# A change to a kernel

A Trainium2 kernel in Tile. Each change is traced through the code before it is run; then its result is given, and at the end why.

## The inputs

From the reference program:

~~~python
D_MODEL = 2048
BATCH = 1
SEQ = 512
DEPTH = 2
DEC_BATCH = 8
DEC_SEQ = 4
PAST_LEN = 512
PAGE_SIZE = 128
DH = 128
H_A = D_MODEL // (2 * DH)
HKV = 2
GRP = H_A // HKV
L_CMP = 32
D_CMP = 16
CMP_R = L_CMP // D_CMP
CMP_HID = 2 * DH
L_SEL = 64
N_TOP = 16
WINDOW = 512
Q_BLOCK = 64
N_KV_SLOTS = 4
H_B = 4
DK_B = D_MODEL // (4 * H_B)
DV_B = D_MODEL // (2 * H_B)
GLA_LR = 16
GLA_GATE_NORM = 16.0
DK_C = 128
H_C = D_MODEL // DK_C
DV_C = D_MODEL // H_C
REC_CHUNK = 16
N_A_LAYERS = (DEPTH + 1) // 2
N_C_LAYERS = DEPTH // 2
EPS = 1e-6
FORCE_SCORE = 1e9
A_SIZES = (H_A * DH, 6 * HKV * DH, 3 * H_A, H_A * DH, H_B * DK_B, H_B * DK_B, H_B * DV_B, GLA_LR, H_B * DV_B)
C_SIZES = (H_C * DK_C, H_C * DK_C, H_C * DV_C, H_C * DV_C)
kernel_name = 'nsa_gla_hgrn2_hybrid_step'
~~~

The reference program's inputs, by name, type and shape:

~~~text
x_prompt: float32 [1, 512, 2048]
x_sample: float32 [8, 4, 2048]
cache_kv: float32 [1, 40, 128, 4, 2, 128]
cache_win: float32 [1, 8, 512, 2, 2, 128]
state_gla: float32 [1, 8, 4, 128, 256]
state_hgrn: float32 [1, 8, 16, 128, 128]
page_table: int32 [8, 4]
a_norm: float32 [1, 2048]
a_w_in: float32 [1, 2048, 6696]
a_gla_w2: float32 [1, 16, 512]
a_gla_b: float32 [1, 512]
a_gla_gn: float32 [1, 256]
a_cmp_pe: float32 [1, 2, 32, 128]
a_cmp_w1: float32 [1, 2, 4096, 256]
a_cmp_b1: float32 [1, 2, 256]
a_cmp_w2: float32 [1, 2, 256, 128]
a_w_out: float32 [1, 2048, 2048]
c_norm: float32 [1, 2048]
c_w_in: float32 [1, 2048, 8192]
c_lb_logits: float32 [2, 2048]
c_gn: float32 [1, 128]
c_w_out: float32 [1, 2048, 2048]
final_norm: float32 [2048]
~~~

## The kernel

This version passes the check below. Parts that the changes do not touch are left out, as marked.

~~~python
from contextlib import ExitStack
import numpy as np
import concourse.bacc as _bacc
import concourse.bass as bass
import concourse.tile as _tile
from concourse import mybir
from concourse._compat import with_exitstack
from concourse.bass_utils import run_bass_kernel_spmd as _run
from concourse.masks import make_identity
F32 = mybir.dt.float32
F32R = mybir.dt.float32r
I32 = mybir.dt.int32
U32 = mybir.dt.uint32
AF = mybir.ActivationFunctionType
ALU = mybir.AluOpType
AX = mybir.AxisListType
P = 128
D = 2048
KT = D // P
TP = 512
NB = 8
NS = 4
TS = NB * NS
T = TP + TS
TH = T // 2
EPS = 1e-6
NEG = -1e30
QSC = 128.0 ** -0.5
OFF_Q, OFF_KV, OFF_G, OFF_ZA, OFF_QB, OFF_KB, OFF_VB, OFF_LR, OFF_ZB = (
    0, 1024, 2560, 2584, 3608, 4120, 4632, 5656, 5672)
NC2 = 324
HEAP = 55
RGRAN = 17
NBANK = 4
NRAW = 3
ZLAG = 3
PAGES = 9
DECODE_AFTER = 7
class Block:
    def __init__(self, load, nraw, width, products, evac, needs=None):
        self.load, self.nraw, self.width = load, nraw, width
        self.products, self.evac, self.needs = products, evac, needs
        self.ps, self.pre = None, None
        self.now = False
class Lane:
    def __init__(self):
        self.tasks, self.when = [], 0.0
    @property
    def wake(self):
        return self.when() if callable(self.when) else self.when
LAT = 200.0
SQGAP = 900.0
COST = {"V": (62.0, 1.05), "A": (100.0, 0.84), "G": (110.0, 2.2), "S": (50.0, 0.0)}
FAST = {"tensor_scalar", "tensor_scalar_max", "memset"}
class Engine:
    def __init__(self, kern, real, key):
        self.kern, self.real, self.key = kern, real, key
    def __getattr__(self, op):
        f = getattr(self.real, op)
        def call(*args, **kw):
            self.kern.account(self.key, op, args, kw)
            return f(*args, **kw)
        return call
class Chip:
    def __init__(self, kern, nc):
        self.real, self.tensor = nc, nc.tensor
        self.vector, self.scalar = Engine(kern, nc.vector, "V"), Engine(kern, nc.scalar, "A")
        self.gpsimd, self.sync = Engine(kern, nc.gpsimd, "G"), Engine(kern, nc.sync, "S")
class Kern:
    def __init__(self, ctx, tc, a, o):
        self.ctx, self.tc = ctx, tc
        self.nc = Chip(self, tc.nc)
        self.a, self.o = a, o
        self.clk = 0.0
        self.et = {"V": 0.0, "A": 0.0, "G": 0.0, "S": 0.0, "dma": 0.0}
        self.rdy, self.last = {}, {}
        self.ring, self.held = {"s": [], "gm": []}, {}
        self.lanes, self.order = {}, []
        self.flags = set()
        self.uid = 0
        self.R = None
    def nm(self, s):
        self.uid += 1
        return f"{s}{self.uid}"
    def g(self, s="g", shape=None, dt=F32):
        return self.heap.tile(shape or [P, T], dt, name=self.nm(s), tag="g", bufs=HEAP)
    def r(self, s="r", shape=None, dt=F32):
        return self.R.tile(shape or [P, T], dt, name=self.nm(s), tag="r", bufs=RGRAN)
    def sm(self, s, shape, bufs=3, dt=F32):
        return self.small.tile(shape, dt, name=self.nm(s), tag=s, bufs=bufs)
    def const(self, s, shape, dt=F32):
        return self.cst.tile(shape, dt, name=s, tag=s, bufs=1)
    def psum_tile(self, tag, shape, bufs):
        t = self.psum.tile(shape, F32, name=self.nm(tag), tag=tag, bufs=bufs)
        self.last[t.name] = self.psum_free(tag, 1, bufs)
        self.ring[tag].append(t.name)
        return t
    def psum_free(self, tag, n, bufs):
        times = sorted((float("inf") if x in self.held else self.last[x] for x in self.ring[tag]), reverse=True)
        return times[bufs - n] + LAT if len(times) > bufs - n else 0.0
    def bank(self, reads=1):
        t = self.psum_tile("s", [P, 512], NBANK)
        self.held[t.name] = reads
        return t
    def account(self, eng, op, args, kw):
        aps = [x for x in list(args) + list(kw.values()) if hasattr(x, "tensor") and hasattr(x, "shape")]
        if not aps or op in ("value_load", "preload_act_table_set"):
            return
        outs = [x for x in (kw.get("out", args[0] if args else None), kw.get("accum_out")) if x is not None]
        names = {x.name for x in outs}
        start = max([self.et[eng]] + [self.rdy.get(x.name, 0.0) + LAT for x in aps if x.name not in names]
                    + [max(self.rdy.get(x, 0.0), self.last.get(x, 0.0)) + LAT for x in names])
        n = 1
# ... lines 114 to 118 left out
        if op == "dma_start":
            self.et[eng] = start + (1040.0 if eng == "G" else 60.0)
            self.et["dma"] = max(self.et["dma"], start) + n * outs[0].shape[0] * 4 / 300.0
            end = self.et["dma"] + 1900.0
        else:
            fix, per = COST[eng]
            if eng == "V" and op in FAST:
                per = 0.55
            if op == "reciprocal":
                per = 6.8
            end = self.et[eng] = start + fix + per * n
        for x in aps:
            self.last[x.name] = max(self.last.get(x.name, 0.0), end)
            if x.name in self.held and x.name not in names:
                self.held[x.name] -= 1
                if not self.held[x.name]:
                    del self.held[x.name]
        for x in names:
            self.rdy[x] = end
    def pe(self, cost, out, ins):
        start = max([self.clk] + [self.rdy.get(x.name, 0.0) + LAT for x in ins])
        w = self.last.get(out.name, 0.0)
        if w > start:
            start = w + LAT
        self.clk = start + cost
        for x in ins:
            self.last[x.name] = max(self.last.get(x.name, 0.0), self.clk)
        self.last[out.name] = self.rdy[out.name] = self.clk
    def at(self, *tiles, d=0.0, banks=0):
        t = max([self.rdy.get(x.name, 0.0) + LAT + d for x in tiles] + [0.0])
        return (lambda: max(t, self.psum_free("s", banks, NBANK))) if banks else t
    def later(self, ns):
        return self.clk + ns
    def mm(self, out, lhsT, rhs, start=True, stop=True, **kw):
        n = 1
        for d in rhs.shape[1:]:
            n *= d
        m = 1
        for d in lhsT.shape[1:]:
            m *= d
        if "tile_position" in kw:
            cost = (26.0 + 0.42 * n) if m <= 32 else (0.33 * n if n > 128 else 88.0)
        elif lhsT.dtype == F32R:
            cost = max(109.0, 0.4453 * n + 4.0)
        else:
            cost = 2 * max(111.0 if m > 32 else 37.0, n / 1.2 + 2.0)
        self.pe(cost, out, (lhsT, rhs))
        return self.nc.tensor.matmul(out, lhsT, rhs, start=start, stop=stop, **kw)
    def tr(self, out, in_, ident, **kw):
        self.pe(55.0 if in_.shape[0] <= 32 else 109.0, out, (in_,))
        return self.nc.tensor.transpose(out, in_, ident, **kw)
    def cp(self, out, in_):
        n = 1
        for d in out.shape[1:]:
            n *= d
        if max(self.et["A"], 0) + COST["A"][0] + COST["A"][1] * n <= self.et["V"] + COST["V"][0] + COST["V"][1] * n:
            return self.nc.scalar.copy(out, in_)
        return self.nc.vector.tensor_copy(out, in_)
    def scale(self, out, x, w):
        n = x.shape[-1]
        if self.et["A"] + COST["A"][0] + COST["A"][1] * n <= self.et["V"] + COST["V"][0] + 0.55 * n:
            return self.nc.scalar.activation(out, x, AF.Copy, scale=w)
        return self.nc.vector.tensor_scalar(out, x, w, None, op0=ALU.mult)
    def tt(self, out, x, y, op):
        return self.nc.vector.tensor_tensor(out, x, y, op=op)
    def put(self, lane, *tasks):
        if lane not in self.lanes:
            self.lanes[lane] = Lane()
        self.lanes[lane].tasks.extend(tasks)
    def spawn(self, task):
        self.put(self.nm("t"), task)
    def store(self, dst, src, flag=None):
        def task():
            yield self.at(src)
            self.nc.sync.dma_start(dst, src)
            self.flags.add(flag)
        self.spawn(task())
    def wait(self, *flags):
        while not self.flags.issuperset(flags):
            yield self.later(300.0)
    def step(self, key):
        lane = self.lanes[key]
        try:
            w = next(lane.tasks[0])
            lane.when = self.clk if w is None else w
        except StopIteration:
            lane.tasks.pop(0)
            if not lane.tasks:
                del self.lanes[key]
    def pump(self):
        go = True
        while go:
            go = False
            for key in list(self.lanes):
                if key in self.lanes and self.lanes[key].wake <= self.clk:
                    self.step(key)
                    go = True
    def force(self, done):
        turns = 0
        while not done():
            turns += 1
            if not self.lanes or turns > 40000:
                raise RuntimeError("nothing left to run")
            key = min(self.lanes, key=lambda k: self.lanes[k].wake)
            t = self.lanes[key].wake
            if t == float("inf"):
                raise RuntimeError("no bank is ever free")
            self.clk = max(self.clk, t)
            self.step(key)
    def until(self, *flags):
        self.force(lambda: self.flags.issuperset(flags))
    def drain(self):
        self.force(lambda: not self.lanes)
    def stream(self, blocks, pieces):
# ... lines 233 to 239 left out
        def load():
            while state["raw"] < min(state["free"] + NRAW, len(raws)):
                b, i = raws[state["raw"]]
                t = self.wp.tile([P, 1024], F32, name=self.nm("wr"), tag="wr", bufs=NRAW)
                b.load(i, t)
                raw_t[(b, i)] = t
                state["raw"] += 1
        def split_to(n):
            while state["split"] < min(n, len(pieces)):
# ... lines 249 to 251 left out
                hi = self.wp.tile([P, 512], F32R, name=self.nm("wh"), tag="wh", bufs=4)
                lo = self.wp.tile([P, 512], F32R, name=self.nm("wl"), tag="wl", bufs=4)
# ... lines 254 to 289 left out
        def load(i, t):
            k0 = order[8 * i]
            src = w[k0 * P:(k0 + 8) * P, c0:c0 + M].rearrange("(k p) c -> p k c", p=P)
            nc.sync.dma_start(t[:, :8 * M].rearrange("p (k c) -> p k c", k=8), src)
# ... lines 294 to 308 left out
    def sigmoid_of(self, x, e):
        nc = self.nc
        yield self.at(x)
        nc.vector.tensor_scalar_max(e, x, -40.0)
        yield self.at(e)
        nc.scalar.activation(e, e, AF.Exp, scale=-1.0)
        nc.scalar.activation(e, e, AF.Ln, bias=1.0)
        nc.scalar.activation(e, e, AF.Exp, scale=-1.0)
        yield self.at(e)
    def v2(self, t):
        return t[:, :T].rearrange("p (h n) -> p h n", h=2)
    def evac_scaled(self, name, done=None, scale=None):
        def evac(ps):
            t = self.g(name)
            if scale is None:
                self.nc.vector.tensor_tensor(self.v2(t), ps[:, :, :TH], self.v2(self.rstd), op=ALU.mult)
            else:
                self.nc.vector.scalar_tensor_tensor(self.v2(t), ps[:, :, :TH], scale, self.v2(self.rstd),
                                                    op0=ALU.mult, op1=ALU.mult)
            done(t)
        return evac
# ... lines 330 to 434 left out
        self.ptab = self.const("ptab", [1, 32], I32)
# ... lines 436 to 439 left out
    def constants1(self):
        ps = self.bank()
        self.tr(ps[:, :16], self.rows0, self.ident[:16, :16])
        self.nc.vector.tensor_copy(self.w_a, ps[:, :16])
        ps = self.bank()
        for k in range(24):
            self.mm(ps[:, :P], self.onesr, self.onesr)
        self.nc.vector.tensor_copy(self.sm("warm", [P, 1], bufs=1), ps[:, 0:1])
# ... lines 448 to 451 left out
        yield self.at(self.rows, banks=1)
# ... lines 453 to 455 left out
        yield self.at(self.pes, banks=1)
# ... lines 457 to 478 left out
        yield self.at(banks=1)
# ... lines 480 to 485 left out
        yield self.at(banks=1)
# ... lines 487 to 494 left out
        self.gw2 = self.g("gw2", [P, 512])[:16]
        nc.sync.dma_start(self.gw2, a["a_gla_w2"][0])
        self.cw2 = self.g("cw2", [P, 2, 2, P])
# ... lines 498 to 501 left out
    def win_task(self):
        yield from self.wait("rstd2")
        for b in range(NB):
            yield self.later(30000.0)
            self.nc.gpsimd.dma_start(self.o["win_sample"][0, b, 0:508].rearrange("t s h d -> t (s h d)"),
                                     self.a["cache_win"][0, b, 4:512].rearrange("t s h d -> t (s h d)"))
    def load_x(self, c):
        nc, a = self.nc, self.a
        for i in range(5):
            t = (self.r if c < 3 else self.g)("xt", [P, 512])
            s = slice(c * 512, (c + 1) * 512)
            if i < 4:
                nc.sync.dma_start(t, a["x_prompt"][0, i * P:(i + 1) * P, s])
            else:
                nc.sync.dma_start(t[:TS], a["x_sample"].rearrange("b t d -> (b t) d")[:, s])
            self.xt[(c, i)] = t
# ... lines 518 to 522 left out
        def squares(c, xt):
            junk = self.g("junk", [P, 512])
            for i in range(5):
                n = P if i < 4 else TS
                nc.scalar.activation(junk[:n], xt[i][:n], AF.Square, accum_out=ss[:n, i, c:c + 1])
                yield self.later(SQGAP)
            self.sqn += 1
# ... lines 530 to 572 left out
        yield self.at(dg, banks=2)
# ... lines 574 to 580 left out
    def split_x(self, kt, x, w):
        nc = self.nc
        hi, lo = self.g("xh", dt=F32R), self.g("xl", dt=F32R)
        nc.scalar.activation(hi, x, AF.Copy, scale=w)
        nc.vector.scalar_tensor_tensor(lo, x, w, hi.bitcast(F32), op0=ALU.mult, op1=ALU.subtract)
        return hi, lo
    def together(self, gens, width):
        gens, live = list(gens), []
# ... lines 589 to 603 left out
    def thrice(self, t):
        x = self.sm("thr", [P, 3 * TS], bufs=2)
        self.nc.vector.tensor_copy(x.rearrange("p (a b) -> p a b", a=3), t[:, TP:T].unsqueeze(1).to_broadcast([P, 3, TS]))
        return x
    def recurrence(self, q, k, la, vT, s0, out_p, out_s, gn, done):
        nc, ident = self.nc, self.ident
        nv = len(vT)
        V = float(P * nv)
# ... lines 612 to 624 left out
        def local():
            nonlocal d
            yield self.at(d)
            qh = self.r("qh")
            nc.scalar.activation(qh, d, AF.Exp)
            nc.scalar.activation(d, d, AF.Exp, scale=-1.0)
            yield self.at(qh)
            self.tt(qh, qh, q, ALU.mult)
            yield self.at(d)
            self.tt(d, d, k, ALU.mult)
            fac[1] = (d, qh)
            d = None
        def blocks32():
            return [(c, g, slice(32 * g, 32 * g + 32), c * P + 32 * g) for c in range(4) for g in range(4)]
# ... lines 639 to 678 left out
        def middle():
            d, e = self.r("lv"), self.R.tile([P, 16, 48], F32, name=self.nm("lq"), tag="lq", bufs=1)
# ... lines 681 to 697 left out
        def products():
            yield self.at(self.qz, *[t for ts in fac.values() for t in ts], *[t for ts in S0 for t in ts], banks=2)
            A, B = self.bank(reads=7), self.bank(reads=4)
# ... lines 701 to 754 left out
        def entering():
            qe = self.r("qe")
            passed["qe"] = qe
            yield self.at(b)
            nc.scalar.activation(qe, b, AF.Exp)
            yield self.at(qe)
            self.tt(qe, qe, q, ALU.mult)
            for s in range(2):
                nc.vector.tensor_copy(self.qz[:, :, s, 4 * s:4 * s + 4],
                                      qe[:, TP + 16 * s:TP + 16 * s + 16].rearrange("p (j t) -> p j t", t=NS))
# ... lines 765 to 863 left out
        yield self.at(sql, banks=2)
# ... lines 865 to 877 left out
    def silu_of(self, z, e):
        yield from self.sigmoid_of(z, e)
        self.tt(e, e, z, ALU.mult)
    def gate_out(self, z, getter, setter):
        e = self.g("e")
        yield from self.silu_of(z, e)
        while getter() is None:
            yield self.later(500.0)
        y = getter()
        yield self.at(y, e)
        self.tt(y, y, e, ALU.mult)
        setter(y)
    def gates_task(self):
        nc = self.nc
        gl = self.gl
        e = self.g("ge")
        yield from self.sigmoid_of(gl[32:64, :], e[32:64, :])
        self.gt = self.const("gt", [P, 4, 32])
        self.gts = self.const("gts", [TS, 32])
        yield self.at(e, banks=1)
# ... lines 898 to 901 left out
        yield self.at(banks=1)
# ... lines 903 to 917 left out
    def gla_task(self, h, t):
        nc = self.nc
        yield from self.wait("consts")
        x = self.r("gx")
        yield self.at(self.gw2, self.gl, banks=2)
        for hf in range(2):
            ps = self.bank()
            s = slice(hf * TH, (hf + 1) * TH)
            self.mm(ps[:, :TH], self.gw2[:, h * P:(h + 1) * P], self.gl[0:16, s])
            nc.vector.tensor_scalar(x[:, s], ps[:, :TH], self.gla_b[:, h:h + 1], None, op0=ALU.add)
        la = self.r("la")
# ... lines 929 to 937 left out
        def done(ys):
            self.ob[2 * h], self.ob[2 * h + 1] = ys
        def s0(j, hf):
            return a["state_gla"][0, 4 * hf:4 * hf + 4, h, :, j * P:(j + 1) * P].rearrange("b k v -> k b v")
        def out_s(j, hf):
            return o["gla_sample"][0, 4 * hf:4 * hf + 4, h, :, j * P:(j + 1) * P].rearrange("b k v -> k b v")
        def out_p(j):
            return o["gla_prompt"][0, 0, h, :, j * P:(j + 1) * P]
        yield from self.recurrence(t["q"], t["k"], la, [t["v0"], t["v1"]], s0, out_p, out_s, self.gla_gn, done)
        self.flags.add(f"gla{h}")
    def kv_out(self, n, t):
        nc, o = self.nc, self.o
        yield self.at(t, banks=1)
        ps = self.bank()
        for c in range(4):
            self.tr(ps[:, c * P:(c + 1) * P], t[:, c * P:(c + 1) * P], self.ident)
        r = self.g("vtok", [P, 4, P])
        yield self.at(ps)
        self.cp(r, ps.rearrange("p (c d) -> p c d", c=4))
# ... lines 957 to 961 left out
        yield self.at(banks=1)
        ps = self.bank()
        self.tr(ps[:TS, :P], t[:, TP:T], self.ident)
        if n >= 8:
            s = self.snw[:, n - 8, :]
        elif n >= 6:
            s = self.snk[:, n - 6, :]
        else:
            s = self.sm("snt", [TS, P], bufs=2)
        nc.vector.tensor_copy(s, ps[:TS, :P])
        if n < 8:
            self.store(o["kv_rows_sample"][0].rearrange("b t s h d -> (b t) (s h d)")[:, n * P:(n + 1) * P], s)
        if n in (6, 7, 10, 11):
            self.vtok[n] = r
        self.kvdone += 1
        if self.kvdone == 12:
            yield self.at(self.snw)
            for b in range(NB):
                nc.sync.dma_start(o["win_sample"][0, b, 508:512].rearrange("t s h d -> t (s h d)"),
                                  self.snw[b * NS:(b + 1) * NS].rearrange("p n d -> p (n d)"))
        self.flags.add(f"kv{n}")
    def cache_tile(self, alloc, slot, b, half, eng=None):
        eng = eng or self.nc.sync
        t = alloc("pg", [P, 2, 256])
        rows = self.a["cache_kv"][0].rearrange("n p s h d -> n p s (h d)")
        for k in range(2):
            i = b * 4 + half * 2 + k
            page = eng.value_load(self.ptab[0:1, i:i + 1], min_val=0, max_val=39)
            self.et["S"] += 400.0
            eng.dma_start(t[:, k, :], rows[bass.ds(page, 1), :, slot, :].rearrange("o p c -> (o p) c"))
        return t
    def cmp_fetch(self, ph, slot):
        for b in (4 * ph, 4 * ph + 1):
            if (ph, slot) not in self.cmpf:
                self.cmpt[(slot, b)] = [self.cache_tile(self.g, slot, b, hf) for hf in range(2)]
        self.cmpf.add((ph, slot))
    def cmp_prep(self, ph, slot, nxt=None):
        nc = self.nc
        yield from self.wait("peT")
        hi = self.R.tile([P, 16, NC2], F32R, name=self.nm("ch"), tag="ch", bufs=1)
        lo = self.R.tile([P, 16, NC2], F32R, name=self.nm("cl"), tag="cl", bufs=1)
        self.cmpd[(ph, slot)] = (hi, lo)
        seqs = list(range(4 * ph, 4 * ph + 4))
        tiles = self.cmpt
        self.cmp_fetch(ph, slot)
        def put(src, col, n):
            d = hi[:, :, col:col + n]
            nc.scalar.copy(d, src)
            nc.vector.tensor_tensor(lo[:, :, col:col + n], src, d.bitcast(F32), op=ALU.subtract)
        def one(n, b, h):
            t = tiles[(slot, b)]
            yield self.at(*t, banks=1)
            ps = self.bank(reads=2)
            for pg in range(4):
                self.tr(ps[:, pg * P:(pg + 1) * P], t[pg // 2][:, pg % 2, h * P:(h + 1) * P], self.ident)
            yield self.at(ps)
            put(ps.rearrange("p (n q) -> p q n", q=16), (n * 2 + h) * 32, 32)
# ... lines 1019 to 1022 left out
        for n, b in enumerate(seqs):
            yield from self.together([one(n, b, h) for h in range(2)], 2)
            del tiles[(slot, b)]
            if n < 2:
                tiles[(slot, b + 2)] = [self.cache_tile(self.g, slot, b + 2, hf) for hf in range(2)]
        if ph == 1:
            for h in range(2):
                yield from self.wait(f"kv{slot * 2 + h}")
                put(self.kT[slot * 2 + h][:, :TP].rearrange("p (n q) -> p q n", q=16), 256 + h * 32, 32)
        if nxt:
            self.cmp_fetch(*nxt)
        self.flags.add(f"cmp{ph}{slot}")
    def cmp_block(self, ph, slot):
        nc, a = self.nc, self.a
        NP = 256 if ph == 0 else 320
        N = NP + 2
        w1 = a["a_cmp_w1"][0, slot]
        def load(i, t):
            nc.sync.dma_start(t.rearrange("p (q e) -> p q e", q=4),
                              w1[i * 512:(i + 1) * 512, :].rearrange("(q p) e -> p q e", p=P))
        def products(n, hi, lo, ps):
            ch, cl = self.cmpd[(ph, slot)]
            for q in range(2):
                rp = 2 * n + q
                r, p = rp // 16, rp % 16
                xh, xl = ch[:, p, r:r + N], cl[:, p, r:r + N]
                for hh in range(2):
                    c = slice(q * 256 + hh * P, q * 256 + (hh + 1) * P)
                    for lw, rx, f, l in ((hi, xh, rp == 0, False), (hi, xl, False, False), (lo, xh, False, rp == 31)):
                        self.mm(ps[:, hh, :N], lw[:, c], rx, start=f, stop=l)
                self.pump()
        def evac(ps):
            xs = []
            bt = self.sm("cb", [P, 2], bufs=2)
            for hh in range(2):
                nc.vector.tensor_tensor(bt[:, hh:hh + 1], ps[:, hh, NP:NP + 1],
                                        self.cmp_b1[:, slot * 2 + hh:slot * 2 + hh + 1], op=ALU.add)
                x = self.g("cx")
                nc.vector.tensor_scalar(x[:, :NP], ps[:, hh, :NP], bt[:, hh:hh + 1], None, op0=ALU.add)
                xs.append(x)
            self.put("cmp_post", self.cmp_post(ph, slot, NP, xs))
        return Block(load, 8, 512, products, evac, [f"cmp{ph}{slot}"])
    def cmp_post(self, ph, slot, NP, xs):
        nc = self.nc
        gs = []
        for x in xs:
# ... lines 1069 to 1082 left out
            del u
        yield self.at(*gs, self.cw2, banks=1)
        ps = self.bank(reads=1 + ph if slot == 0 else 1 + 4 * ph)
        if slot == 0:
            for hh in range(2):
                self.mm(ps[:, :NP], self.cw2[:, 0, hh, :], gs[hh], start=(hh == 0), stop=(hh == 1))
            nc.vector.tensor_copy(self.kcs[:, ph * 256:(ph + 1) * 256], ps[:, :256])
            if ph == 1:
                nc.vector.tensor_copy(self.kcp, ps[:, 256:320])
        else:
            for k in range(2 + 2 * ph):
                c0, m = (k * P, P) if k < 2 else (256 + 32 * (k - 2), 32)
                for hh in range(2):
                    self.mm(ps[:m, k * P:(k + 1) * P], gs[hh][:, c0:c0 + m], self.cw2[:, 1, hh, :],
                            start=(hh == 0), stop=(hh == 1))
            nc.vector.tensor_copy(self.vc[:, 2 * ph:2 * ph + 2, :], ps[:, :256].rearrange("p (k d) -> p k d", k=2))
# ... lines 1099 to 1102 left out
    def weigh(self, sums, gate):
        nc = self.nc
        w = self.sm("wgh", [P, 1], bufs=6)
        nc.vector.reciprocal(w, sums)
        nc.vector.tensor_tensor(w, w, gate, op=ALU.mult)
        return w
    def prompt_cmp(self, h):
# ... lines 1110 to 1113 left out
        yield self.at(q, banks=1)
        S = self.bank()
# ... lines 1116 to 1120 left out
        yield self.at(st, banks=1)
        S = self.bank()
# ... lines 1123 to 1140 left out
        yield self.at(pc, banks=1)
# ... lines 1142 to 1149 left out
        if h % 4 == 0:
# ... lines 1151 to 1154 left out
            for kind in range(2):
                k = self.kT[(4, 8)[kind] + g]
                yield self.at(k)
                hi, lo = self.r("kh", dt=F32R), self.r("kl", dt=F32R)
# ... lines 1159 to 1165 left out
    def prompt_tile(self, h, i, pct):
# ... lines 1167 to 1170 left out
        W = (i + 1) * P
        pt = {}
        khl = self.khl
        if i:
            yield self.at(q)
            qs = self.R.tile([P, 2, P], F32R, name=self.nm("qs"), tag="qs", bufs=2)
# ... lines 1177 to 1179 left out
        def side(kind):
            yield self.at(*([khl[kind][1], qs] if i else [q]), banks=1)
            S = self.bank(reads=2)
            if i:
                hi, lo = khl[kind]
                for x, k in ((0, hi), (1, hi), (0, lo)):
                    self.mm(S[:, :W], qs[:, x], k[:, :W], start=(k is hi and x == 0), stop=(k is lo))
            else:
                self.mm(S[:, :W], q[:, s], self.kT[(4, 8)[kind] + g][:, :W])
            yield self.at(S)
            nc.vector.tensor_tensor(S[:, s], S[:, s], self.causal, op=ALU.add)
# ... lines 1191 to 1209 left out
        yield self.at(pt[0], pt[1], pct, banks=1)
        O = self.bank()
        self.mm(O[:, :P], self.vcp[:, g, :], pct[:, i, :], stop=False)
        for kind in range(2):
            v = self.vtok[(6, 10)[kind] + g]
            for j in range(i + 1):
                self.mm(O[:, :P], v[:, j, :], pt[kind][:, j, :], start=False, stop=(kind == 1 and j == i))
        yield self.at(O)
        self.cp(q[:, s], O[:, :P])
        self.pcount[h] += 1
        if self.pcount[h] == 4:
            self.flags.add(f"pu{h}")
    def decode(self):
        nc, ident, a = self.nc, self.ident, self.a
        yield from self.wait("ratt", "gates", "kv10", "kv11", "kvc00", "kvc01", "kvc10", "kvc11")
        yield from self.wait(*[f"pu{h}" for h in range(DECODE_AFTER + 1)])
        self.khl = None
        yield self.at(self.qd)
        self.odec = self.g("odec", [P, 256])
        orow = self.r("orow", [P, 2, P])
        items = [(0, 0), (1, 0), (0, 1), (1, 1)]
        feed = []
        for gr, kind in items:
            bs = range(4 * gr, 4 * gr + 4)
            feed += [(kind, 0, b, hf) for b in bs for hf in range(2)] + [(kind, 1, b, hf) for hf in range(2) for b in bs]
        pages = {}
        def fetch():
            while feed and len(pages) < PAGES:
                kind, sl, b, hf = key = feed.pop(0)
                if kind == 0:
                    t = self.cache_tile(self.r, 2 + sl, b, hf)
                else:
                    t = self.r("pw", [P, 2, 256])
                    src = a["cache_win"][0, b, hf * 256:(hf + 1) * 256, sl].rearrange("(k p) h d -> p k (h d)", p=P)
                    nc.sync.dma_start(t, src)
                pages[key] = t
        fetch()
        pn = self.sm("pn", [P, 2, 2, 32], bufs=1)
        yield self.at(banks=1)
        S = self.bank()
        for gr in range(2):
            for kind in range(2):
                for b in range(4 * gr, 4 * gr + 4):
                    rows = slice(32 * (b % 4), 32 * (b % 4) + 32)
                    c = (gr * 2 + kind) * 32
                    for g in range(2):
                        self.mm(S[rows, c:c + 32], self.qd[:, g, b, :], self.kT[(4, 8)[kind] + g][:, TP:T], start=(g == 0),
                                stop=(g == 1), tile_position=(0, 32 * (b % 4)))
        yield self.at(S)
        nc.vector.tensor_tensor(pn, S[:, :P].rearrange("p (a k c) -> p a k c", a=2, k=2),
                                self.newneg.unsqueeze(2).to_broadcast([P, 2, 2, 32]), op=ALU.add)
        for gr in range(2):
            yield self.at(banks=1)
            S = self.bank(reads=2)
            for bl in range(4):
                b = 4 * gr + bl
                for g in range(2):
                    self.mm(S[32 * bl:32 * bl + 32, :32], self.qd[:, g, b, :],
                            self.kcs[:, (b * 2 + g) * 32:(b * 2 + g + 1) * 32], start=(g == 0), stop=(g == 1),
                            tile_position=(0, 32 * bl))
            yield self.at(S)
            p = self.sm("pdc", [P, 32], bufs=1)
            nc.vector.memset(p, 0.0)
            nm = self.sm("dnm", [P, 1], bufs=2)
            nc.vector.tensor_reduce(nm, S[:, 0:31], axis=AX.X, op=ALU.max, negate=True)
            yield self.at(nm)
            sm = self.sm("dsm", [P, 1], bufs=2)
            nc.scalar.activation(p[:, 0:31], S[:, 0:31], AF.Exp, bias=nm, accum_out=sm)
            yield self.at(p)
            w = self.weigh(sm, self.gr[gr][:, 0:1])
            p4 = self.r("pd4", [P, 4, 32])
            nc.vector.tensor_scalar(p4, p.unsqueeze(1).to_broadcast([P, 4, 32]), w, None, op0=ALU.mult)
            yield self.at(p4, banks=1)
# ... lines 1283 to 1290 left out
            O = self.bank()
# ... lines 1292 to 1296 left out
        for gr, kind in items:
            bs = list(range(4 * gr, 4 * gr + 4))
            yield self.at(banks=1)
            S = self.bank(reads=2)
            def scores(b, g, t):
                rows = slice(32 * (b % 4), 32 * (b % 4) + 32)
                self.mm(S[rows, :], self.qd[:, g, b, :], t[:, :TP], start=(g == 0), stop=(g == 1),
                        tile_position=(0, 32 * (b % 4)))
            for g in range(2):
                kct = []
                for b in bs:
                    ts = [pages[(kind, 0, b, hf)] for hf in range(2)]
                    yield self.at(*ts, banks=1)
                    ps = self.bank()
# ... lines 1311 to 1316 left out
                    if g:
                        del ts
                        for hf in range(2):
                            del pages[(kind, 0, b, hf)]
                        fetch()
                yield self.at(*kct)
                for b, t in zip(bs, kct):
# ... lines 1324 to 1356 left out
            new = self.snk if kind == 0 else self.snw[:, 2:4]
            yield self.at(pt, ptn, *[pages[(kind, 1, b, 0)] for b in bs], banks=1)
            O = self.bank(reads=2)
            for pg in range(4):
                if pg == 2:
                    for b in bs:
                        del pages[(kind, 1, b, 0)]
                    fetch()
                    yield self.at(*[pages[(kind, 1, b, 1)] for b in bs])
                for b in bs:
                    rc = slice(32 * (b % 4), 32 * (b % 4) + 32)
                    self.mm(O[rc, :256], pt[:, pg, rc], pages[(kind, 1, b, pg // 2)][:, pg % 2, :], start=(pg == 0), stop=False,
                            tile_position=(0, 32 * (b % 4)))
            for b in bs:
                del pages[(kind, 1, b, 1)]
                rc = slice(32 * (b % 4), 32 * (b % 4) + 32)
                self.mm(O[rc, :256], ptn[:, rc], new.rearrange("p g d -> p (g d)"), start=False, stop=True,
                        tile_position=(0, 32 * (b % 4)))
            fetch()
            yield self.at(O)
            od = orow[:, gr, :]
# ... lines 1378 to 1383 left out
        yield self.at(orow, banks=1)
# ... lines 1385 to 1390 left out
        def out(h):
            by = lambda t: t.rearrange("p (b t) -> p b t", t=NS)
            b4 = self.odec.rearrange("p (b g r t) -> p b g r t", b=NB, g=2, r=4)[:, :, h // 4, h % 4, :]
            yield from self.wait(f"za{h}")
            yield self.at(self.q[h])
            nc.vector.tensor_tensor(by(self.q[h][:, TP:T]), b4, by(self.zs[:, h, :]), op=ALU.mult)
            self.O[h] = self.q[h]
        for h in range(8):
            self.spawn(out(h))
    def close_r(self):
        if self.R is not None:
            self.R.release()
            self.R = None
    def open_r(self, name):
        self.att = None
        self.close_r()
        self.R = self.tc.alloc_tile_pool(name=name, bufs=1, reuse_waits="tile")
    def open_rec(self, name):
        self.open_r(name)
        self.att = (self.r("attT", [P, 4, P]), self.sm("attD", [P, 4, 32], bufs=1), self.sm("ats", [P, TS], bufs=1))
        self.vs = [self.sm("vs", [P, P], bufs=2) for _ in range(2)]
        self.v3 = [self.sm("v3", [P, P], bufs=2, dt=F32R) for _ in range(2)]
        self.kes = self.sm("kes", [P, P], bufs=1, dt=F32R)
        for t in (*self.att, *self.vs):
            self.nc.gpsimd.memset(t, 0.0)
        for t in (*self.v3, self.kes):
            self.nc.gpsimd.memset(t.bitcast(F32), 0.0)
        self.turn = 0
    def call(self, fn):
        def task():
            fn()
            yield
        return task()
    def parts(self, kt, load, alloc, *flags):
        nc = self.nc
        if load is not None:
            yield from self.wait(f"spill{kt}")
            o = self.g("ob")
            nc.sync.dma_start(o, load)
            yield from self.wait(*flags)
        else:
            yield from self.wait(*flags)
            while self.O[kt] is None:
                yield self.later(300.0)
            o = self.O[kt]
        yield self.at(o)
        hi, lo = alloc("oh", dt=F32R), alloc("ol", dt=F32R)
        nc.scalar.copy(hi, o)
        yield self.at(hi)
# ... lines 1440 to 1443 left out
    def out_blocks(self, w, order, res, w_next, final, ahead):
# ... lines 1445 to 1447 left out
        rts = {}
        def fetch(m):
            if m < KT and m not in rts:
                t = self.g("rt")
                nc.sync.dma_start(t, res[m])
                rts[m] = t
        def make(m):
            def evac(ps):
                x = rts.pop(m)
                fetch(m + 2)
                nc.vector.tensor_tensor(self.v2(x), ps[:, :, :TH], self.v2(x), op=ALU.add)
                self.spawn(post(x))
            def post(x):
                yield self.at(x)
                if not final:
                    nc.sync.dma_start(self.x1res[m], x)
                    self.xhl[m] = self.split_x(m, x, w_next[:, m:m + 1])
# ... lines 1465 to 1476 left out
            b = self.gemm_block(w, (m * P, P), lambda kt: self.ohl[kt], evac, order, ahead=ahead if m == 0 else None)
            if final and m == KT - 1:
                self.by_halves(b, rts, lambda kt: self.ohl[kt], order)
            if m == 0:
                def pre():
                    fetch(0)
                    fetch(1)
                b.pre = pre
            return b
        return [make(m) for m in range(KT)]
    def norm_task(self):
        nc = self.nc
        acc = self.acc
        rstd = self.g("rstd")
        for h in range(2):
            yield self.at(acc, banks=1)
            ps = self.bank()
            self.mm(ps[:, :TH], self.ones, acc[:, h * TH:(h + 1) * TH])
            nc.scalar.activation(rstd[:, h * TH:(h + 1) * TH], ps[:, :TH], AF.Ln, scale=1.0 / D, bias=self.epsc)
        nc.scalar.activation(rstd, rstd, AF.Exp, scale=-0.5)
        self.rstd = rstd
        self.flags.add("rstd2")
    def y_block(self, m, x, part=None):
        nc = self.nc
        if m == 0:
            self.open_r("rout")
            self.yrow = self.R.tile([P, 4, D], F32, name=self.nm("yrow"), tag="yrow", bufs=1)
# ... lines 1504 to 1506 left out
        yield self.at(x, banks=1)
# ... lines 1508 to 1512 left out
        if c1 == 4:
            yield self.at(banks=1)
            ps = self.bank()
            self.tr(ps[:TS, :P], x[:, TP:T], self.ident)
            if m // 4 not in self.ysm:
                self.ysm[m // 4] = self.g("ys", [P, 4, P])
            nc.scalar.copy(self.ysm[m // 4][:TS, m % 4, :], ps[:TS, :P])
    def by_halves(self, b, rts, xhl, order):
# ... lines 1521 to 1523 left out
        def half(n, hi, lo, ps, part):
            t0, t1 = parts[part]
            for q in range(4):
                xh, xl = xhl(order[4 * n + q])
                w = slice(q * P, (q + 1) * P)
                first, last = (n == 0 and q == 0), (n == 3 and q == 3)
                for lw, rx, f, l in ((hi, xh, first, False), (hi, xl, False, False), (lo, xh, False, last)):
                    self.mm(ps[:, part, :t1 - t0], lw[:, w], rx[:, t0:t1], start=f, stop=l)
                self.pump()
        def done(part, ps):
            x = rts[KT - 1]
            t0, t1 = parts[part]
            s = slice(t0, t1)
            nc.vector.tensor_tensor(x[:, s], ps[:, part, :t1 - t0], x[:, s], op=ALU.add)
            yield self.at(x)
            sq = self.g("sq")
            nc.scalar.activation(sq[:, s], x[:, s], AF.Square)
            yield self.at(sq)
            nc.vector.tensor_tensor(self.acc[:, s], self.acc[:, s], sq[:, s], op=ALU.add)
            yield from self.y_block(KT - 1, x, part)
            yield from self.finish(part)
        def products(n, hi, lo, ps):
            kept.append((hi, lo))
            half(n, hi, lo, ps, 0)
            if n == 3:
                self.spawn(done(0, ps))
                for k, (h, l) in enumerate(kept):
                    half(k, h, l, ps, 1)
        b.products, b.evac = products, lambda ps: self.spawn(done(1, ps))
    def layer_a(self):
        nc, a, o = self.nc, self.a, self.o
        w = a["a_w_in"][0]
        xhl = lambda kt: self.xhl[kt]
        self.kT, self.vtok, self.q = {}, {}, [None] * 8
        self.ob, self.O, self.ohl = [None] * 8, [None] * 16, [None] * 16
        self.cmpd, self.cmpt, self.cmpf, self.kvdone = {}, {}, set(), 0
        self.kcp = self.const("kcp", [P, 64])
        self.vcp = self.const("vcp", [P, 2, P])
        self.snk = self.const("snk", [TS, 2, P])
        self.snw = self.const("snw", [TS, 4, P])
        blocks = []
        def gb(c0, name, done, scale=None, needs=None):
            ready = (lambda kt: self.until(f"xk{kt}")) if len(blocks) < 2 else None
            b = self.gemm_block(w, (c0, P), xhl, self.evac_scaled(name, done, scale), needs=needs, ready=ready)
            blocks.append(b)
            return b
        def gl_load(i, t):
            nc.gpsimd.memset(t[:, :512], 0.0)
            v = t[:, :512].rearrange("p (k c) -> p k c", k=8)
            rows = w[i * 1024:(i + 1) * 1024, :]
            nc.gpsimd.dma_start(v[:, :, 0:16], rows[:, OFF_LR:OFF_LR + 16].rearrange("(k p) c -> p k c", p=P))
            nc.gpsimd.dma_start(v[:, :, 32:56], rows[:, OFF_G:OFF_G + 24].rearrange("(k p) c -> p k c", p=P))
        def gl_evac(ps):
            self.until("rstd")
            self.gl = self.g("gl")
            nc.vector.tensor_tensor(self.v2(self.gl)[:64], ps[:64, :, :TH], self.v2(self.rstd)[:64], op=ALU.mult)
            self.spawn(self.gates_task())
        def kv_block(n, needs=None):
            def done(x):
                if n in (0, 1, 2, 3, 4, 5, 8, 9):
                    self.kT[n] = x
                self.put("kv", self.kv_out(n, x))
            return gb(OFF_KV + n * P, "kv", done, needs=needs)
        def early(b):
            def evac(ps):
                t = self.g("kv")
                self.cp(self.v2(t), ps[:, :, :TH])
                self.spawn(scaled(t))
            def scaled(t):
                yield from self.wait("rstd")
                yield self.at(self.rstd, t)
                nc.vector.tensor_tensor(t, t, self.rstd, op=ALU.mult)
                b.late(t)
            b.evac = evac
        def cmp_one(ph, slot, nxt):
            b = self.cmp_block(ph, slot)
            ev = b.evac
            def evac(ps):
                ev(ps)
                if nxt:
                    self.put("H", self.cmp_prep(*nxt, {(0, 1): (1, 0), (1, 0): (1, 1)}.get(nxt)))
                else:
                    for n in range(4):
                        del self.kT[n]
                    self.put("H", self.call(lambda: self.open_rec("rgla")), *self.gla_wait)
                    self.gla_wait = None
            b.evac = evac
            blocks.append(b)
        self.gla_wait = []
        def gla_blocks(h, t, keys, needs=None):
            def got(key):
                def done(x):
                    t[key] = x
                    if key == "v1":
                        task = self.gla_task(h, t)
                        if self.gla_wait is None:
                            self.put("H", task)
                        else:
                            self.gla_wait.append(task)
                return done
            for key in keys:
                off = {"q": OFF_QB + h * P, "k": OFF_KB + h * P, "v0": OFF_VB + 2 * h * P,
                       "v1": OFF_VB + (2 * h + 1) * P}[key]
                gb(off, "g" + key, got(key), scale=QSC if key == "q" else None, needs=needs)
        def q_block(h):
            def done(x):
                if h == 0:
                    def ratt():
                        self.open_r("ratt")
                        self.flags.add("ratt")
                    self.put("H", self.call(ratt))
                self.q[h] = x
                self.put("P", self.prompt_cmp(h))
                if h == 7:
                    self.put("D", self.call(fill_qd), self.decode())
            gb(OFF_Q + h * P, "q", done, scale=QSC, needs=["gla3"] if h == 0 else None)
        def fill_qd():
            self.zs = self.g("zs", [P, 8, TS])
            self.qd = self.r("qd", [P, 2, NB, 32])
            nc.gpsimd.memset(self.qd, 0.0)
            for h in range(8):
                nc.vector.tensor_copy(self.qd[:, h // 4, :, h * 4:h * 4 + 4],
                                      self.q[h][:, TP:T].rearrange("p (b t) -> p b t", t=NS))
        def zb_block(j, needs=None):
            def done(z):
                def setter(y):
                    self.store(self.spill[8 + j], y, f"spill{8 + j}")
                self.spawn(self.gate_out(z, lambda: self.ob[j], setter))
            gb(OFF_ZB + j * P, "z", done, needs=needs)
        def za_block(j):
            def gate(z):
                e = self.g("e")
                yield from self.silu_of(z, e)
                yield self.at(e)
                nc.vector.tensor_copy(self.zs[:, j, :], e[:, TP:T])
                yield from self.wait(f"pu{j}")
                yield self.at(self.q[j])
                self.tt(self.q[j][:, :TP], self.q[j][:, :TP], e[:, :TP], ALU.mult)
                self.flags.add(f"za{j}")
            gb(OFF_ZA + j * P, "z", lambda z: self.spawn(gate(z))).now = j == 7
        heads = [{}, {}, {}, {}]
        for n in range(4):
            b = kv_block(n)
            if n < 4:
                b.late = (lambda n: lambda t: (self.kT.__setitem__(n, t), self.put("kv", self.kv_out(n, t))))(n)
                early(b)
        gl = self.gemm_block(w, (0, 64), xhl, gl_evac)
        gl.load = gl_load
        blocks.append(gl)
        cmp_one(0, 0, (0, 1))
        gla_blocks(0, heads[0], ("q", "k"))
# ... lines 1675 to 1696 left out
        def load0(i, t):
            self.load_x(0 if i == 0 else 2)
            x0(i, t)
            if i == 0:
                self.small_loads()
        def load1(i, t):
            x1(i, t)
            self.load_x(1 if i == 0 else 3)
# ... lines 1705 to 1731 left out
        def done(ys):
            self.oc[h] = ys[0]
        def s0(j, hf):
            return a["state_hgrn"][0, 4 * hf:4 * hf + 4, h].rearrange("b k v -> k b v")
        def out_s(j, hf):
            return o["hgrn_sample"][0, 4 * hf:4 * hf + 4, h].rearrange("b k v -> k b v")
        def out_p(j):
            return o["hgrn_prompt"][0, 0, h]
        yield from self.recurrence(q, k, r, [t["i"]], s0, out_p, out_s, self.c_gn, done)
        self.flags.add(f"hg{h}")
    def layer_c(self):
# ... lines 1743 to 1746 left out
        def gb(c0, name, done, needs=None):
            blocks.append(self.gemm_block(w, (c0, P), xhl, self.evac_scaled(name, done), needs=needs))
        def z_done(kt):
            def done(z):
                def setter(y):
                    self.O[kt] = y
                self.spawn(self.gate_out(z, lambda: self.oc[kt], setter))
            return done
        for h in range(16):
            t = {}
            def got(key, t=t, h=h):
                def done(x):
                    t[key] = x
                    if key == "i":
                        self.put("H", self.hgrn_task(h, t))
                return done
# ... lines 1763 to 1770 left out
        def evac0(ps):
            self.open_rec("rhg")
            self.O, self.oc = [None] * 16, [None] * 16
            self.until("rstd2")
            ev0(ps)
        blocks[0].evac = evac0
        return blocks
    def program(self):
        nc, a, o, tc, ctx = self.nc, self.a, self.o, self.tc, self.ctx
        self.cst = ctx.enter_context(tc.tile_pool(name="cst", bufs=1))
        self.small = ctx.enter_context(tc.tile_pool(name="small", bufs=1))
        self.wp = ctx.enter_context(tc.tile_pool(name="wp", bufs=1))
        self.heap = ctx.enter_context(tc.tile_pool(name="heap", bufs=1))
        self.psum = ctx.enter_context(tc.tile_pool(name="psum", bufs=1, space=bass.MemoryType.PSUM))
        self.dram = ctx.enter_context(tc.tile_pool(name="dscr", bufs=1, space=bass.MemoryType.DRAM))
        self.xres = [self.dram.tile([P, T], F32, name=f"xres{k}", tag=f"xres{k}", bufs=1) for k in range(KT)]
        self.x1res = [self.dram.tile([P, T], F32, name=f"x1res{k}", tag=f"x1res{k}", bufs=1) for k in range(KT)]
        spill = [self.dram.tile([P, T], F32, name=f"spill{k}", tag=f"spill{k}", bufs=1) for k in range(KT)]
# ... lines 1789 to 1800 left out
        def parts_a():
            gens = []
            for n, kt in enumerate(order_a):
                fl = [] if n < 4 else ["xfree"]
                if kt >= 8:
                    gens.append(self.parts(kt, self.spill[kt], self.g, *fl))
                else:
                    gens.append(self.parts(kt, None, lambda s, dt=F32: self.r(s, dt=dt), "rmid"))
            return self.together(gens, 3)
        def to_rmid():
            yield from self.wait("attention", "xfree")
            self.open_r("rmid")
            self.flags.add("rmid")
        def start_parts():
            self.put("O", parts_a())
            self.put("M", to_rmid())
        blocks[-2].pre = start_parts
        def ahead_a(n, order):
            if n == 0:
                self.flags.add("xfree")
            self.until(*[f"ao{kt}" for kt in order[4 * n:4 * n + 4]])
        out_a = self.out_blocks(a["a_w_out"][0], order_a, self.xres, self.w_c, False, ahead_a)
        def parts_c():
            gens = [self.parts(kt, None, self.g, *([] if kt < 4 else ["xfree2"])) for kt in range(16)]
            return self.together(gens, 3)
        def ahead_c(n, order):
            if n == 0:
                self.flags.add("xfree2")
                self.ysm = {}
            self.until(*[f"co{kt}" for kt in order[4 * n:4 * n + 4]])
        out_c = self.out_blocks(a["c_w_out"][0], list(range(16)), self.x1res, None, True, ahead_c)
        layer_c = self.layer_c()
        def start_parts_c():
            self.phase, self.ohl = "c", [None] * KT
            self.put("O", parts_c())
# ... lines 1836 to 1846 left out
        yield self.at(self.acc, banks=1)
# ... lines 1848 to 1875 left out
def kernel_body(ctx: ExitStack, tc, ins, outs):
    ctx.enter_context(tc.manual_schedule())
    Kern(ctx, tc, ins, outs).program()
_INS = ("x_prompt", "x_sample", "cache_kv", "cache_win", "state_gla", "state_hgrn", "page_table", "a_norm", "a_w_in",
        "a_gla_w2", "a_gla_b", "a_gla_gn", "a_cmp_pe", "a_cmp_w1", "a_cmp_b1", "a_cmp_w2", "a_w_out", "c_norm", "c_w_in",
        "c_lb_logits", "c_gn", "c_w_out", "final_norm")
_OUTS = {
# ... lines 1883 to 1888 left out
def build(shapes):
    nc = _bacc.Bacc("TRN2", target_bir_lowering=False, num_devices=1)
    ins = {n: nc.dram_tensor(f"in_{n}_dram", s, d, kind="ExternalInput").ap() for n, (s, d) in shapes.items()}
    outs = {n: nc.dram_tensor(f"out_{i}_dram", s, F32, kind="ExternalOutput").ap()
            for i, (n, s) in enumerate(_OUTS.items())}
    with _tile.TileContext(nc) as tc:
        kernel_body(tc, ins, outs)
    return nc
def kernel(**inputs):
    arrays = {n: np.asarray(inputs[n]) for n in _INS}
    nc = build({n: (a.shape, mybir.dt.from_np(a.dtype)) for n, a in arrays.items()})
    r = _run(nc, [{f"in_{n}_dram": a for n, a in arrays.items()}], core_ids=[0])
    return tuple(r.results[0][f"out_{i}_dram"] for i in range(len(_OUTS)))
~~~

## The check

Each version is built for the chip and then run in the instruction-level simulator with its race detector on. The run must end, and the outputs must be finite and agree with the reference within bounds. A version can fail by a data race, a semaphore race, a deadlock, NaN or inf, wrong values, a read of memory that it has not written, or a refusal by the build. The simulator fills memory that was never written with NaN and refuses most reads of bytes that still belong to an earlier tile. Tile gives a tile its slot at its first write; tiles of one tag take their slots in the order in which the code first writes them, while other ready work may be reordered; a deadlock over slots is found when the kernel is built. The race detector takes semaphore waits and drains, with what follows from them, as order. Queue order serves between TensorE's matmuls and transposes, except in the row-tile case below; on another engine it does not order a compute instruction's write after an earlier compute instruction's read, whatever the distance. It also counts as data races, when nothing orders them, two engines on one PSUM bank and 32-partition quadrant, reads included; two matmuls from different row tiles of one tiling mode into one bank and quadrant; and two Pool instructions in which different Q7 cores both read or both write the same 16 partitions, the cores being counted from each operand's start partition. A wait on an engine's compute instruction covers its earlier compute instructions. Most reads of SBUF or PSUM bytes last written under another tensor's name are refused, padding included.

## Change 1, to the kernel above

~~~diff
--- before.py
+++ after.py
@@ -34,7 +34,7 @@
 NBANK = 4
 NRAW = 3
 ZLAG = 3
-PAGES = 9
+PAGES = (9, 8)
 DECODE_AFTER = 7
 class Block:
     def __init__(self, load, nraw, width, products, evac, needs=None):
@@ -1234,16 +1234,17 @@
             feed += [(kind, 0, b, hf) for b in bs for hf in range(2)] + [(kind, 1, b, hf) for hf in range(2) for b in bs]
         pages = {}
         def fetch():
-            while feed and len(pages) < PAGES:
+            while feed and sum(key[1] == feed[0][1] for key in pages) < PAGES[feed[0][1]]:
                 kind, sl, b, hf = key = feed.pop(0)
+                alloc = (self.r, self.g)[sl]
                 if kind == 0:
-                    t = self.cache_tile(self.r, 2 + sl, b, hf)
+                    t = self.cache_tile(alloc, 2 + sl, b, hf)
                 else:
-                    t = self.r("pw", [P, 2, 256])
+                    t = alloc("pw", [P, 2, 256])
                     src = a["cache_win"][0, b, hf * 256:(hf + 1) * 256, sl].rearrange("(k p) h d -> p k (h d)", p=P)
                     nc.sync.dma_start(t, src)
                 pages[key] = t
-        fetch()
+        self.vtok = None
         pn = self.sm("pn", [P, 2, 2, 32], bufs=1)
         yield self.at(banks=1)
         S = self.bank()
@@ -1255,6 +1256,8 @@
                     for g in range(2):
                         self.mm(S[rows, c:c + 32], self.qd[:, g, b, :], self.kT[(4, 8)[kind] + g][:, TP:T], start=(g == 0),
                                 stop=(g == 1), tile_position=(0, 32 * (b % 4)))
+        self.kT = None
+        fetch()
         yield self.at(S)
         nc.vector.tensor_tensor(pn, S[:, :P].rearrange("p (a k c) -> p a k c", a=2, k=2),
                                 self.newneg.unsqueeze(2).to_broadcast([P, 2, 2, 32]), op=ALU.add)
@@ -1629,6 +1632,7 @@
             def done(x):
                 if h == 0:
                     def ratt():
+                        self.gl = self.gw2 = self.cw2 = None
                         self.open_r("ratt")
                         self.flags.add("ratt")
                     self.put("H", self.call(ratt))
~~~

### Trace

**1. The diff, hunk by hunk.**
- `PAGES = (9, 8)`: separate limits for K pages (sl 0) and V pages (sl 1).
- `fetch`: counts pages of the head entry's kind. K pages come from `self.r` (tag "r", 17 slots) and V pages from `self.g` (tag "g", 55 slots).
- `self.vtok = None` replaces the first `fetch()`.
- After the new-row score matmuls: `self.kT = None`, then `fetch()`.
- `ratt` also sets `self.gl = self.gw2 = self.cw2 = None`.

**2. Loop of `fetch`, first trip.** The feed per item is 8 K then 8 V. K rises 0 to 8. The head turns V, so V rises 0 to 8. The head is then item 1's K, and 8 < 9 admits one. K is 9, and the head's test 9 < 9 stops it. The comprehension's `key` is scoped to itself, so the later `kind, sl, b, hf = key = feed.pop(0)` is sound.

**3. Is a page ever used before it is fetched?** In item 0, g = 1, each b deletes two K pages. K goes 9, 7, 9 and so on, until all seven remaining K pages of item 1 are in, leaving K = 8. The head is then V with V = 8, which stops. At `pg == 2` four V pages go and four of item 1 enter. After the last four go, four more enter and then one K page of item 2. Item 1 therefore has all 8 K and 8 V when indexed. Items 2 and 3 repeat this, and the last trip ends with an empty feed. No KeyError and no starvation.

**4. Does R overflow?** The old limit was 9 pages of both kinds in R; the new one is 9 K pages only. R use by pages never exceeds the old figure.

**5. Do V pages fit a heap slot?** A page is 2·256·4 = 2048 bytes per partition. The heap tile [P, 544] is 2176 bytes. The slot size is unchanged.

**6. Heap count.** Eight slots are newly asked for. Dropped before the first V fetch: kT 4, 5, 8, 9 (0..3 were removed by `del self.kT[n]`), vtok 6, 7, 10, 11, and gl, gw2, cw2. That is 11, all allocated through `self.g`. If those eleven otherwise lived through decode, the demand falls by three. Whether an unseen line drops some of them earlier in the old version is not printed, so the absolute peak cannot be formed.

**7. Is vtok or kT still wanted?** Printed vtok readers are in `prompt_tile`. Decode waits on `f"pu{h}"` for 0..7, each set after `pcount[h] == 4`, following the O matmuls. The late writer `self.vtok[n] = r` runs before flags kv10 and kv11, which are awaited; kv6 and kv7 tiles had to exist for the prompt tiles. kT is read in the `for gr in range(2)` score loop, and the None comes after it. `cmp_prep` reads of kT precede the awaited "kvc" flags. Later printed scores take `self.kcs` or `kct`, and the new V rows come from snk and snw. Part of decode is left out.

**8. Are gl, gw2 and cw2 finished at `ratt`?** gw2 and self.gl are read in `gla_task`. `ratt` is put on lane "H" behind those tasks, and q block 0 has `needs=["gla3"]`. `gates_task` copies `gl = self.gl` locally, so its object survives. cw2 is read in `cmp_post`, on its own lane: could it be later than `ratt`? The last `cmp_post` is queued in the same evac that queues `open_rec("rgla")`, before four gla recurrences. No explicit flag closes it, but the distance is four heads of work; a miss would stop the build with a None operand.

**9. Reuse hazards.** A V page written by a sync DMA lands in a slot last read by PE or DVE. The release depends on all accessors, and the score matmuls were issued before the release and before `fetch()`. The sync queue therefore waits on earlier work, with no cycle in these lines. The DMA fills the whole [P, 2, 256], and the matmul reads only that under the same name. The operands stay fp32 in SBUF, legal for DMA and PE. No PSUM bank or row tile changes.

**10. Timing.** The first page DMAs start somewhat later and more are prefetched. Values do not depend on that. Lanes may shift order, which moves heap allocations slightly; the three-slot saving gives margin.

**11. Weighing.** No certain fault was found. The riskiest access is the V page entering the heap; it is closed by `self.kT = None` before `fetch()`, together with the vtok and `ratt` drops. The residual risk is a slot deadlock or a late cw2 read. The forecast is a pass.

Verdict before the run: it passes the check (chance of passing: 77 in 100).

### Result

The version deadlocked.

~~~text
DeadlockException: Deadlock detected!
Tile oh2187_13485 (needed by I-13487, InstTensorCopy from kernel.py::62) is waiting for a slot of tag 'g' of pool 'heap' (bufs=55); all of that tag's slots are held by ob2182_13476, ob2183_13478, ob2184_13480, odec1887_11318, oh2185_13482, pw2141_13266, pw2142_13268, pw2143_13270, pw2144_13272, pw2145_13286, pw2146_13288, pw2147_13290, pw2148_13292, q1119_7839, q1162_8051, q1234_8356, q1315_8687, q1522_9734, q1565_9942, q1637_10247, q1718_10578, rstd173_883, xh100_517, xh109_546, xh114_578, xh126_633, xh131_645, xh136_663, xh146_692, xh37_314, xh47_341, xh52_353, xh57_366, xh63_398, xh68_410,  [cut]
If the tiles on a line above must be live at the same time, raise bufs= for their tag or give some of them another tag.
  line 1903, in kernel: nc = build({n: (a.shape, mybir.dt.from_np(a.dtype)) for n, a in arrays.items()})
  line 1898, in build: with _tile.TileContext(nc) as tc:
~~~

## Trying a fix

The copy into `oh2187`, issued by `parts`, needs a heap slot. All 55 are held; the printed list, which is cut, names `ob2182` to `ob2184`, `oh2185`, `odec1887`, eight `q` and `pw2141` to `pw2148`. `parts_a` runs beside `decode`. The eight `pw` are V pages of item (1, 1), whose reads and `del` come after this copy. Change 1 moved them from `self.r` to `self.g` with `alloc = (self.r, self.g)[sl]`. Likely 32 `xh`/`xl`, `rstd`, `zs`, `odec` and eight `q` make 43; with eight pages and four parts' tiles that is 55. The dropped tiles were likely already gone here, so they pay nothing. The heap must hold no V page while `parts_a` runs. R has room for the last item's within its nine pages; item (0, 1) needs a gate.

~~~diff
--- before.py
+++ after.py
@@ -1234,8 +1234,10 @@
             feed += [(kind, 0, b, hf) for b in bs for hf in range(2)] + [(kind, 1, b, hf) for hf in range(2) for b in bs]
         pages = {}
+        def in_r(key):
+            return key[1] == 0 or (key[0] == 1 and key[2] >= 4)
         def fetch():
-            while feed and sum(key[1] == feed[0][1] for key in pages) < PAGES[feed[0][1]]:
+            while feed and sum(in_r(key) == in_r(feed[0]) for key in pages) < PAGES[0 if in_r(feed[0]) else 1]:
                 kind, sl, b, hf = key = feed.pop(0)
-                alloc = (self.r, self.g)[sl]
+                alloc = self.r if in_r(key) else self.g
                 if kind == 0:
                     t = self.cache_tile(alloc, 2 + sl, b, hf)
@@ -1377,4 +1379,6 @@
                         tile_position=(0, 32 * (b % 4)))
             fetch()
+            if (gr, kind) == items[2]:
+                self.flags.add("vheap")
             yield self.at(O)
             od = orow[:, gr, :]
@@ -1817,5 +1821,5 @@
             self.flags.add("rmid")
         def start_parts():
-            self.put("O", parts_a())
+            self.put("O", self.wait("vheap"), parts_a())
             self.put("M", to_rmid())
         blocks[-2].pre = start_parts
~~~

The last item's V pages share R's limit of nine with its K pages, the total R carried before the change. Each K pair deleted admits V pages, so all eight are in before use. The flag `vheap` is set once item (0, 1) has dropped its V pages, and `decode` needs nothing from lane "O", so the gate opens. The first three items keep the heap pages. Remaining risks are left-out heap users later on, or shifted lane timing near 55 slots. Chance of passing: 77 in 100.

The patched version deadlocked.

~~~text
DeadlockException: Deadlock detected!
Tile e2211_13560 (needed by I-13582, InstTensorScalarPtr from kernel.py::62) is waiting for a slot of tag 'g' of pool 'heap' (bufs=55); all of that tag's slots are held by ob2192_13496, ob2193_13498, ob2196_13504, odec1887_11318, oh2185_13482, oh2187_13485, oh2189_13488, oh2194_13500, ol2186_13483, ol2188_13486, ol2190_13489, ol2195_13501, q1119_7839, q1162_8051, q1234_8356, q1315_8687, q1522_9734, q1565_9942, q1637_10247, q1718_10578, rstd173_883, xh100_517, xh109_546, xh114_578, xh126_633, xh131_645, xh136_663, xh146_692, xh37_314, xh47_341, xh52_353, xh57_366, xh63_398, xh68_410, xh73_422,  [cut]
Tile wr2226_13651 (needed by I-13652, InstDMACopy from kernel.py::62) is waiting for a slot of tag 'wr' of pool 'wp' (bufs=3); all of that tag's slots are held by wr2146_13286, wr2170_13414, wr2210_13552.
[cut]
~~~

### A second try, on top of the first

The first fault is gone: no `pw` tile appears in the printed list. The patch fell short, as the 43 long-lived tiles plus `parts_a` leave too little. By `e2211` four parts hold eight tiles, `oh2185` to `ol2195`, and three more hold `ob2192`, `ob2193` and `ob2196` while waiting for `xfree`: 54. The list is cut; the last is likely the `z` of a late gate block, and its `e`, written by `tensor_scalar_max` in `sigmoid_of`, finds no slot. The `wr2226` line likely follows from that stall. The change moved the lanes' timing, so the parts now fill the heap before that gate's `e`. The gate has to hold every part until the input tiles `xh` and `xl` are finished with, which `ahead_a` marks with `xfree` before it asks for any `ao`.

~~~diff
--- before.py
+++ after.py
@@ -1821,5 +1821,5 @@
             self.flags.add("rmid")
         def start_parts():
-            self.put("O", self.wait("vheap"), parts_a())
+            self.put("O", self.wait("vheap", "xfree"), parts_a())
             self.put("M", to_rmid())
         blocks[-2].pre = start_parts
~~~

Until `xfree` the heap holds 43 tiles, at most eight V pages, a few gate tiles and the first two `rt` tiles, which fits 55. `ahead_a` sets `xfree` and only then forces the `ao` flags, while `decode` can reach `vheap` without lane "O", so neither wait closes a cycle. After it the 32 input tiles are likely released, giving the parts and the `rt` tiles room. The risk is a left-out line that releases them later than assumed, or another fault behind this one. Chance of passing: 75 in 100.

The patched version passed the check.

The run confirms that the heap's slots suffice with both gates; the patched version was not run on a chip. The fault is cured with more order than the kernel had before: all parts wait, so the first four no longer run ahead of `xfree`. "The gate has to hold every part" is not shown: a narrower hold was never tried. The last item's V pages return to R. Both tries guessed at left-out releases. No run tested whether `vheap`, or the return of the last item's pages to R, is still needed once every part waits for `xfree`, so "The heap must hold no V page while `parts_a` runs" is not shown either. The choice of `fl` in `parts_a` is now idle.

## Why change 1 failed

Two of the check's own rules and `tc.manual_schedule()` decide it: a tile gets its slot at its first write, tiles of one tag are first written in code order, and each engine keeps its instructions in the order written. A holder whose last use stands behind an earlier writer in an engine's order, or depends on work that does, therefore cannot free a slot for that writer, and when no other slot of the tag can come free the build finds this as a deadlock.

Before the change every page lay in R under one limit of nine, so whatever `parts_a` took ahead of "xfree" met no page on the heap. The second deadlock follows the same rule without any page: early parts and a gate's tile together ask for more than `HEAP = 55` while the input halves are likely still held. The kernel before the change also runs four parts ahead of "xfree" and passes, so the order of the lanes matters here; whether change 1 or the first try's wait for `vheap` shifted it is not shown. Bringing the pages home for the last item was thus not enough; what the lanes take at the same time had to be bounded too.

On a chip. The build stops while the instructions are being ordered, so no program exists and nothing reaches a chip.

The trace in hindsight. Step 6 went wrong. It netted eight V pages against eleven dropped tiles, without asking which tiles are live when the pages are. It admitted that the absolute peak could not be formed, yet step 10 dropped the condition and said "the three-slot saving gives margin".

No step visited `start_parts`, `parts_a` or `parts`. There `gens.append(self.parts(kt, self.spill[kt], self.g, *fl))` with an empty `fl` adds up to eight `oh` and `ol` and, at width 3, about three `ob`. With likely 43 long-lived tiles that is 54. Eight pages would make 62, against `HEAP = 55`. Even without pages, 54 leaves one slot for a late gate's `z` and `e`, as the second run showed.

Step 10's claim that a lane shift moves allocations only slightly was unchecked: `at` and `force` model PSUM banks through `psum_free`, but no heap slots, so nothing in them holds a lane back when the heap is full. Step 9's "no cycle in these lines" covered only the DMA's own wait. Step 11 named a slot deadlock as residual risk without following it, and its claim that the V page's entry into the heap is "closed" by the drops is false: the first message shows eight V pages among the holders. Step 8's worry over cw2 is no fault in evidence: the patched version keeps that `ratt` line and passes.

To carry over. When tiles move into another slot tag, add up every tile of that tag that may be live at the same time, including those that concurrent lanes allocate ahead of their flags, instead of netting additions against drops whose lifetimes are not known.
